# A change to a kernel

A Trainium2 kernel in Tile. Each change is traced through the code before it is run; then its result is given, and at the end why.

## The inputs

From the reference program:

~~~python
D_MODEL = 1024
BATCH = 1
SEQ = 1024
DEPTH = 2
N_A_LAYERS = DEPTH // 2
N_B_LAYERS = DEPTH - N_A_LAYERS
M_EXPAND = 2
M_D_INNER = M_EXPAND * D_MODEL
M_HEADDIM = 64
M_HEADS = M_D_INNER // M_HEADDIM
M_GROUPS = 4
M_D_STATE = 128
M_D_CONV = 4
M_CHUNK = 128
M_CONV_DIM = M_D_INNER + 2 * M_GROUPS * M_D_STATE
M_IN_DIM = 2 * M_D_INNER + 2 * M_GROUPS * M_D_STATE + M_HEADS
SB_HEAD_DIM = 64
SB_HEADS = D_MODEL // SB_HEAD_DIM
SB_WIDTH = SB_HEADS * SB_HEAD_DIM
SB_BLOCK = 128
EPS = 1e-6
kernel_name = 'yoco_mamba2_stickbreaking_adaln'
_drawn_inputs = setup_inputs
def setup_inputs(seed: int = 0) -> dict:
    key = jax.random.key(seed)
    ks = jax.random.split(key, 24)
    f32 = jnp.float32
    def nrm(k, shape, fan_in, mult=1.0):
        return jax.random.normal(k, shape, f32) * (mult * fan_in ** -0.5)
    def gain(k, shape):
        return 1.0 + 0.05 * jax.random.normal(k, shape, f32)
    def small(k, shape):
        return 0.01 * jax.random.normal(k, shape, f32)
    x = jax.random.normal(ks[0], (BATCH, SEQ, D_MODEL), f32)
    c = jax.random.normal(ks[1], (BATCH, D_MODEL), f32)
    ada_w = nrm(ks[2], (DEPTH, D_MODEL, 3 * D_MODEL), D_MODEL, 0.5)
    ada_b = small(ks[3], (DEPTH, 3 * D_MODEL))
    norm_g = gain(ks[4], (DEPTH, D_MODEL))
    m_in_w = nrm(ks[5], (N_A_LAYERS, D_MODEL, M_IN_DIM), D_MODEL)
    m_conv_w = nrm(ks[6], (N_A_LAYERS, M_D_CONV, M_CONV_DIM), M_D_CONV)
    m_conv_b = small(ks[7], (N_A_LAYERS, M_CONV_DIM))
    dt0 = jnp.exp(jax.random.uniform(ks[8], (N_A_LAYERS, M_HEADS), f32,
                                     np.log(1e-3).astype(np.float32), np.log(1e-1).astype(np.float32)))
    m_dt_bias = dt0 + jnp.log(-jnp.expm1(-dt0))
    m_a_log = jnp.log(jax.random.uniform(ks[9], (N_A_LAYERS, M_HEADS), f32, 1.0, 16.0))
    m_d = 1.0 + 0.1 * jax.random.normal(ks[10], (N_A_LAYERS, M_HEADS), f32)
    m_norm_g = gain(ks[11], (N_A_LAYERS, M_D_INNER))
    m_out_w = nrm(ks[12], (N_A_LAYERS, M_D_INNER, D_MODEL), M_D_INNER)
    kv_ada_w = nrm(ks[13], (D_MODEL, 2 * D_MODEL), D_MODEL, 0.5)
    kv_ada_b = small(ks[14], (2 * D_MODEL,))
    kv_norm_g = gain(ks[15], (D_MODEL,))
    kv_w = nrm(ks[16], (D_MODEL, 2 * SB_WIDTH), D_MODEL)
    sb_in_w = nrm(ks[17], (N_B_LAYERS, D_MODEL, 2 * SB_WIDTH), D_MODEL)
    sb_out_w = nrm(ks[18], (N_B_LAYERS, SB_WIDTH, D_MODEL), SB_WIDTH)
    final_g = gain(ks[19], (D_MODEL,))
    return {'x': x, 'c': c, 'ada_w': ada_w, 'ada_b': ada_b, 'norm_g': norm_g,
            'm_in_w': m_in_w, 'm_conv_w': m_conv_w, 'm_conv_b': m_conv_b,
            'm_dt_bias': m_dt_bias, 'm_a_log': m_a_log, 'm_d': m_d,
            'm_norm_g': m_norm_g, 'm_out_w': m_out_w,
            'kv_ada_w': kv_ada_w, 'kv_ada_b': kv_ada_b, 'kv_norm_g': kv_norm_g, 'kv_w': kv_w,
            'sb_in_w': sb_in_w, 'sb_out_w': sb_out_w, 'final_g': final_g}
def setup_inputs(seed=0):
    import zlib
    import numpy as np
    out = dict(_drawn_inputs(seed))
    spreads = {}
    factors = {'ada_b': 4.536,
     'm_conv_b': 8.0,
     'm_d': 2.99,
     'm_norm_g': 3.998,
     'kv_ada_b': 8.0,
     'kv_norm_g': 7.829}
    for name, (base, spread) in spreads.items():
        noise = np.random.default_rng([zlib.crc32(name.encode()), seed]).standard_normal(out[name].shape)
        drawn = base * np.exp(spread * noise) if base else spread * noise
        out[name] = __import__('jax').numpy.asarray(drawn.astype(out[name].dtype))
    for name, factor in factors.items():
        out[name] = (out[name] * factor).astype(out[name].dtype)
    return out
~~~

## The kernel

This version passes the check below. Parts that the changes do not touch are left out, as marked.

~~~python
from contextlib import ExitStack
import numpy as np
import concourse.bacc as _bacc
import concourse.bass as bass
import concourse.tile as _tile
from concourse import mybir
from concourse._compat import with_exitstack
from concourse.bass_utils import run_bass_kernel_spmd as _run
from concourse.masks import make_identity
F32 = mybir.dt.float32
F32R = mybir.dt.float32r
AF = mybir.ActivationFunctionType
ALU = mybir.AluOpType
PSUM = bass.MemoryType.PSUM
DRAM = bass.MemoryType.DRAM
P = 128
D = 1024
T = 1024
ND = D // P
NH = 2
HT = T // NH
DI = 2048
G = 4
HPG = 8
NC_ = T // P
CPH = HT // P
EPS = 1e-6
LAG = 3
AVD = 1
NPRE = 5
ADAP = 4
VEC = {}
_o = 0
for _n, _w in (("b_sh0", 8), ("b_sc0", 8), ("b_ga0", 8), ("b_kvsh", 8), ("b_kvsc", 8),
               ("b_sh1", 8), ("b_sc1", 8), ("b_ga1", 8), ("g0", 8), ("g1", 8), ("gkv", 8),
               ("gfin", 8), ("gm", 16), ("cw", 96), ("cb", 24), ("dsk", 16), ("dtb", 32),
               ("alog", 32)):
    VEC[_n] = (_o, _w)
    _o += _w
NV = _o
def f(ap):
    return ap.bitcast(F32)
@with_exitstack
def tile_trunk(ctx, tc, xT, c, vec, ada0, adar, wxbc, wwave, wdt, wz, wmo, wk, wv, wq, wqz, wso, out):
    nc = tc.nc
    V, S, Q, E, Y = nc.vector, nc.scalar, nc.gpsimd, nc.tensor, nc.sync
    def pool(es, name, bufs=1, **kw):
        return es.enter_context(tc.tile_pool(name=name, bufs=bufs, reuse_waits="tile", **kw))
    const = pool(ctx, "const")
    ident = const.tile([P, P], F32, name="ident")
    make_identity(nc, ident)
    ones = const.tile([P, P], F32, name="ones")
    Q.memset(ones, 1.0)
    epsb = const.tile([P, 1], F32, name="epsb")
    Q.memset(epsb, EPS)
    vt = const.tile([P, NV], F32, name="vt")
    def vv(n, i=None, m=1):
        o, w = VEC[n]
        if i is None:
            return vt[:, o:o + w]
        return vt[:, o + i:o + i + m]
    c_d = tc.dram_tile([8, P], F32, name="c_d")
    xs_d = [tc.dram_tile([6, P, T], F32, name=f"xs_d{g}") for g in range(G)]
    ac_d = tc.dram_tile([NC_ * 32, P], F32, name="ac_d")
    ea_d = tc.dram_tile([NC_ * 32, P], F32, name="ea_d")
    ys_d = [[tc.dram_tile([4, P, HT], F32, name=f"ys_d{g}_{hf}") for hf in range(NH)] for g in range(G)]
    x1_d = [[tc.dram_tile([P, HT], F32, name=f"x1_d{d}_{hf}") for hf in range(NH)] for d in range(ND)]
    kh_d = [tc.dram_tile([P, T], F32, name=f"kh_d{p}") for p in range(8)]
    kl_d = [tc.dram_tile([P, T], F32, name=f"kl_d{p}") for p in range(8)]
    vs_d = [tc.dram_tile([4, P, 8, 256], F32, name=f"vs_d{c}") for c in range(2)]
    gs_d = [[tc.dram_tile([P, HT], F32, name=f"gs_d{p}_{hf}") for hf in range(NH)] for p in range(8)]
    mod = const.tile([P, 8, 8], F32, name="mod")
    SH0, SC0, GA0, KSH, KSC, SH1, SC1, GA1 = range(8)
    act = pool(ctx, "act", bufs=32)
    pmm = pool(ctx, "pmm", bufs=2, space=PSUM)
    wp = {}
    def weight_pools(es, n, nr, nw):
        wp["r"] = pool(es, f"wraw{n}", bufs=nr)
        wp["h"] = pool(es, f"whp{n}", bufs=nw)
        wp["l"] = pool(es, f"wlp{n}", bufs=nw)
    esw = ctx.enter_context(ExitStack())
    weight_pools(esw, 0, 2, 2)
    esy = esw.enter_context(ExitStack())
    pdt = pool(esy, "pdtv")
    dtv, wdv, acv, eev, nac = [pdt.tile([P, NC_, 32], F32, name=n)
                               for n in ("dtv", "wdv", "acv", "eev", "nac")]
    def xi(m):
        return (m // 4, m % 4) if m < 16 else (m % 4, 4 + (m - 16) // 4)
    def act_tile(name):
        return act.tile([P, HT], F32R, tag="a", name=name)
    def mm_tile(name):
        return pmm.tile([P, HT], F32, tag="mm", name=name)
    def load_w(src, name, shape=(8, P), parts=1, pin=False):
        r = wp["r"].tile([P, *shape], F32, tag="r", name="r" + name)
        Y.dma_start(out=r, in_=src)
        h = wp["h"].tile([P, *shape], F32R, tag="h", name="h" + name)
        l = wp["l"].tile([P, *shape], F32R, tag="l", name="l" + name)
        n = shape[0] // parts
        for i in range(0, shape[0], n):
# ... lines 100 to 102 left out
            V.tensor_tensor(out=l[:, i:i + n, :], in0=r[:, i:i + n, :], in1=f(h[:, i:i + n, :]),
                            op=ALU.subtract)
        return h, l
    def mm3(ps, wh, wl, xh, xl, first, last):
        E.matmul(ps, wh, xh, start=first, stop=False)
        E.matmul(ps, wh, xl, start=False, stop=False)
        E.matmul(ps, wl, xh, start=False, stop=last)
    def mm3r(ps, xh, xl, wh, wl, first, last):
        E.matmul(ps, xh, wh, start=first, stop=False)
        E.matmul(ps, xh, wl, start=False, stop=False)
        E.matmul(ps, xl, wh, start=False, stop=last)
    def inv_rms(ps, r, t, n):
        S.activation(r, ps, AF.Ln, bias=epsb, scale=1.0 / n)
        S.activation(r, r, AF.Exp, scale=-0.5)
        refine(ps, r, t, n)
    def refine(ps, r, t, n):
        V.scalar_tensor_tensor(out=t, in0=r, scalar=-0.5 / n, in1=r, op0=ALU.mult, op1=ALU.mult)
        V.scalar_tensor_tensor(out=t, in0=ps, scalar=n * EPS, in1=t, op0=ALU.add, op1=ALU.mult)
        V.scalar_tensor_tensor(out=r, in0=t, scalar=1.5, in1=r, op0=ALU.add, op1=ALU.mult)
    def modulate(tp, x, rb, s, b, hi, lo, name):
        hx = tp.tile([P, HT], F32, tag="hx", name="hx" + name)
        V.scalar_tensor_tensor(out=hx, in0=x, scalar=s, in1=rb, op0=ALU.mult, op1=ALU.mult)
        S.activation(hi, hx, AF.Identity, bias=b)
        V.scalar_tensor_tensor(out=lo, in0=hx, scalar=b, in1=f(hi), op0=ALU.add, op1=ALU.subtract)
    h0 = [[None] * NH for _ in range(ND)]
    with ExitStack() as es:
        pp = pool(es, "pp1", bufs=3, space=PSUM)
        pcr = pool(es, "pcr")
        crow = pcr.tile([P, D], F32, name="crow")
        c8 = pcr.tile([8, P], F32, name="c8")
        Y.dma_start(out=c8, in_=c)
        S.activation(c8, c8, AF.Silu)
        tc.keep_in_program_order(S.preload_act_table_set("natural_log_exp_and_others"))
        tri = pcr.tile([P, P], F32, name="tri")
        Q.affine_select(out=tri, in_=ones, pattern=[[1, P]], compare_op=ALU.is_ge, fill=0.0, base=0,
                        channel_multiplier=-1)
# ... lines 139 to 142 left out
        ET = mybir.EngineType
        ms = es0.enter_context(ExitStack())
        ms.enter_context(tc.manual_schedule(engines={ET.PE, ET.Activation, ET.Pool, ET.DVE}))
        xt = [[px.tile([P, HT], F32, name=f"x{d}_{hf}") for hf in range(NH)] for d in range(ND)]
        def load_x(hf, ds):
            for d in ds:
                Y.dma_start(out=xt[d][hf], in_=xT[d, :, hf * HT:(hf + 1) * HT])
        load_x(0, range(4))
        Y.dma_start(out=c_d, in_=c8)
        load_x(0, range(4, ND))
        Y.dma_start(out=crow, in_=c_d.rearrange("j p -> (j p)").partition_broadcast(P))
        NW = 3
        a0s, wws = [], []
        for d in range(ND):
            a0 = pada.tile([P, 2, D], F32, tag="a0", name=f"a0_{d}", bufs=4)
            Y.dma_start(out=a0, in_=ada0[d])
            ww = pada.tile([P, NW, P], F32, tag="ww", name=f"ww{d}", bufs=3)
# ... lines 160 to 165 left out
        rbs = [px.tile([P, HT], F32, name=f"rbx{hf}") for hf in range(NH)]
# ... lines 167 to 169 left out
        def squares(hf, *ds):
            for d in ds:
                sq = [tp.tile([P, HT], F32, tag="sq", name=f"sq{d}_{hf}_{i}", bufs=6) for i in range(2)]
                for i in range(2):
                    S.activation(sq[i], xt[d + i][hf], AF.Square)
                sqp[d, hf] = sq
        def square_add(hf, *ds):
            for d in ds:
                V.tensor_tensor(out=sqp[d, hf][0], in0=sqp[d, hf][0], in1=sqp[d, hf][1], op=ALU.add)
        def square_sum(hf, *ds):
            for d in ds:
                E.matmul(sps[hf], ones, sqp[d, hf][0], start=d == 0, stop=d == ND - 2)
        def rms(hf):
            inv_rms(sps[hf], rbs[hf], tp.tile([P, HT], F32, tag="rt", name=f"rt{hf}"), D)
        def gemv(d):
            for i, m in enumerate((SH0, SC0)):
                a = a0s[d][:, i, :]
                V.scalar_tensor_tensor(out=a, in0=a, scalar=1.0, in1=crow, op0=ALU.mult, op1=ALU.mult,
                                       accum_out=mod[:, m, d:d + 1])
        def split_w(d, eng):
            wh = pada.tile([P, NW, P], F32R, tag="wwh", name=f"wwh{d}", bufs=4)
            wl = pada.tile([P, NW, P], F32R, tag="wwl", name=f"wwl{d}", bufs=4)
            S.copy(wh, wws[d])
            eng.tensor_tensor(out=wl, in0=wws[d], in1=f(wh), op=ALU.subtract)
            whl[d] = wh, wl
        def load_dt():
            raw = wp["r"].tile([P, 8, 32], F32, tag="r", name="rdt")
            Y.dma_start(out=raw, in_=wdt)
            wd = wp["h"].tile([P, 8, 64], F32R, tag="h", name="hdt")
            S.copy(wd[:, :, 0:32], raw)
            V.tensor_tensor(out=wd[:, :, 32:64], in0=raw, in1=f(wd[:, :, 0:32]), op=ALU.subtract)
            return wd
        def bias(d):
            S.activation(mod[:, SC0, d:d + 1], mod[:, SC0, d:d + 1], AF.Identity, scale=vv("g0", d),
                         bias=vv("b_sc0", d))
            S.activation(mod[:, SH0, d:d + 1], mod[:, SH0, d:d + 1], AF.Identity, bias=vv("b_sh0", d))
        def scaled(d, hf):
            Q.tensor_tensor(out=xt[d][hf], in0=xt[d][hf], in1=rbs[hf], op=ALU.mult)
        hxs = {}
        def high(d, hf):
            hx = tp.tile([P, HT], F32, tag="hx", name=f"hx0_{d}_{hf}", bufs=3)
            S.activation(hx, xt[d][hf], AF.Identity, bias=mod[:, SH0, d:d + 1],
                         scale=mod[:, SC0, d:d + 1])
            h0[d][hf] = (act_tile(f"h0h{d}_{hf}"), act_tile(f"h0l{d}_{hf}"))
            S.copy(h0[d][hf][0], hx)
            hxs[d, hf] = hx
        def low(d, hf):
            hi, lo = h0[d][hf]
            V.tensor_tensor(out=lo, in0=hxs.pop((d, hf)), in1=f(hi), op=ALU.subtract)
        def wave_mm(d, hf):
            for m in range(NW):
                mm3(wave[m][:, hf * HT:(hf + 1) * HT], whl[d][0][:, m, :], whl[d][1][:, m, :],
                    *h0[d][hf], d == 0, d == ND - 1)
        wave = [pp.tile([P, T], F32, tag="pr", name=f"prw{m}") for m in range(NW)]
# ... lines 224 to 230 left out
        V.scalar_tensor_tensor(out=vv("b_sc0"), in0=vv("b_sc0"), scalar=1.0, in1=vv("g0"), op0=ALU.add,
                               op1=ALU.mult)
# ... lines 233 to 284 left out
        def conv(m, ps):
            ac = pc.tile([P, T], F32, tag="cv", name=f"cv{m}")
            S.activation(ac, ps, AF.Identity, bias=vv("cb", m), scale=vv("cw", m * 4 + 3))
            for i in range(1, 4):
                V.scalar_tensor_tensor(out=ac[:, i:], in0=ps[:, :T - i], scalar=vv("cw", m * 4 + 3 - i),
                                       in1=ac[:, i:], op0=ALU.mult, op1=ALU.add)
            sv = pc.tile([P, T], F32, tag="sv", name=f"sv{m}")
            S.activation(sv, ac, AF.Silu)
            Y.dma_start(out=xs_d[xi(m)[0]][xi(m)[1]], in_=sv)
        def ada_rest(i):
            dst = mod[:, (GA0, KSH, KSC, SH1, SC1, GA1)[i], :]
            for d in range(ND):
                r = pada.tile([P, D], F32, tag="ar", name=f"ar{i}_{d}", bufs=3)
                Y.dma_start(out=r, in_=adar[i, d])
                if d % ADAP == ADAP - 1:
                    Q.tensor_tensor(out=r, in0=r, in1=crow, op=ALU.mult)
                    S.activation(r, r, AF.Identity, accum_out=dst[:, d:d + 1])
                else:
                    V.scalar_tensor_tensor(out=r, in0=r, scalar=1.0, in1=crow, op0=ALU.mult,
                                           op1=ALU.mult, accum_out=dst[:, d:d + 1])
            bn, gn = ((GA0, "b_ga0", None), (KSH, "b_kvsh", None), (KSC, "b_kvsc", "gkv"),
                      (SH1, "b_sh1", None), (SC1, "b_sc1", "g1"), (GA1, "b_ga1", None))[i][1:]
            if gn is None:
                V.tensor_tensor(out=dst, in0=dst, in1=vv(bn), op=ALU.add)
            else:
                V.scalar_tensor_tensor(out=dst, in0=dst, scalar=1.0, in1=vv(bn), op0=ALU.add,
                                       op1=ALU.add)
                V.tensor_tensor(out=dst, in0=dst, in1=vv(gn), op=ALU.mult)
        def do_dt():
            sb = px.tile([64, T], F32, tag="sq", name="dtsb")
# ... lines 315 to 325 left out
            def tl(n):
                return px.tile(sh, F32, tag="dt" + n, name="dt" + n)
# ... lines 328 to 334 left out
            q = tl("q")
            V.tensor_scalar(out=q, in0=e, scalar1=2.0, scalar2=None, op0=ALU.add)
            V.reciprocal(out=q, in_=q)
            V.tensor_tensor(out=e, in0=e, in1=q, op=ALU.mult)
            z2 = tl("z2")
            V.tensor_tensor(out=z2, in0=e, in1=e, op=ALU.mult)
            V.tensor_scalar(out=q, in0=z2, scalar1=1.0 / 17, scalar2=None, op0=ALU.mult)
            for n in (15, 13, 11, 9, 7, 5, 3):
                V.scalar_tensor_tensor(out=q, in0=q, scalar=1.0 / n, in1=z2, op0=ALU.add, op1=ALU.mult)
            V.scalar_tensor_tensor(out=q, in0=q, scalar=1.0, in1=e, op0=ALU.add, op1=ALU.mult)
            V.tensor_scalar(out=u, in0=u, scalar1=0.0, scalar2=None, op0=ALU.max)
            V.scalar_tensor_tensor(out=dtv, in0=q, scalar=2.0, in1=u, op0=ALU.mult, op1=ALU.add)
            an = px.tile([P, 32], F32, name="an")
            S.activation(an, vv("alog"), AF.Exp)
            a = tl("a")
            V.scalar_tensor_tensor(out=a, in0=dtv, scalar=-1.0, in1=an.unsqueeze(1).to_broadcast(sh),
                                   op0=ALU.mult, op1=ALU.mult)
            pa = mm_tile("pacum")
            a2 = a.rearrange("p c h -> p (c h)")
            E.matmul(pa[:, 0:256], tri, a2, start=True, stop=True)
            E.matmul(pa[:, 256:512], ones, a2, start=True, stop=True)
            V.tensor_copy(acv.rearrange("p c h -> p (c h)"), pa[:, 0:256])
            V.tensor_tensor(out=a2, in0=pa[:, 256:512], in1=acv.rearrange("p c h -> p (c h)"),
                            op=ALU.subtract)
            S.activation(eev.rearrange("p c h -> p (c h)"), pa[:, 256:512], AF.Exp)
            S.activation(a, a, AF.Exp)
            V.tensor_tensor(out=wdv, in0=a, in1=dtv, op=ALU.mult)
            V.tensor_scalar(out=nac, in0=acv, scalar1=-1.0, scalar2=None, op0=ALU.mult)
            pt2 = mm_tile("ptac")
            act2 = px.tile([P, 2, P], F32, name="act2")
            eat2 = px.tile([P, 2, P], F32, name="eat2")
            for i in range(2):
                E.transpose(pt2[:, i * P:(i + 1) * P],
                            acv.rearrange("p c h -> p (c h)")[:, i * P:(i + 1) * P], ident)
            V.tensor_copy(act2.rearrange("p a b -> p (a b)"), pt2[:, 0:256])
            S.activation(eat2.rearrange("p a b -> p (a b)"), pt2[:, 0:256], AF.Exp)
# ... lines 371 to 373 left out
        for g in range(G):
            order += [4 * g, 4 * g + 1, 4 * g + 2, 4 * g + 3, 16 + g, 20 + g]
        todo = [m for m in order if m >= NW]
        do_dt()
        for m in range(NW):
            raw = pc.tile([P, T], F32, tag="rw", name=f"rw{m}", bufs=2)
            S.copy(raw, wave[m])
            conv(m, raw)
        for n, m in enumerate(todo):
            wh, wl = wnext if n == 0 else load_w(wxbc[m], f"x{m}")
            ps = pp.tile([P, T], F32, tag="pr", name=f"pr{m}")
            for k in range(ND):
                for hf in range(NH):
                    mm3(ps[:, hf * HT:(hf + 1) * HT], wh[:, k, :], wl[:, k, :], *h0[k][hf],
                        k == 0, k == ND - 1)
            conv(m, ps)
            if n >= 3 and n % 3 == 0 and n // 3 <= 6:
                ada_rest(n // 3 - 1)
    pyr = pool(esy, "pyr", bufs=3)
    pxa = pool(esy, "pxa")
    with ExitStack() as es:
        ms = es.enter_context(ExitStack())
        ms.enter_context(tc.manual_schedule(engines={mybir.EngineType.PE}))
        py = pool(es, "p2y", bufs=2)
        pst = pool(es, "p2s")
        pq = pool(es, "p2q", bufs=2)
        pw = pool(es, "p2w", bufs=2)
        ppt = pool(es, "p2t", space=PSUM)
        def zproj(g, hf, j, dst):
            wh, wl = load_w(wz[4 * g + j], f"z{g}_{hf}_{j}")
            ps = mm_tile(f"pz{g}_{hf}_{j}")
            for k in range(ND):
                mm3(ps, wh[:, k, :], wl[:, k, :], *h0[k][hf], k == 0, k == ND - 1)
                if k == ND - 1:
                    S.copy(dst, ps)
                yield
        def load_g(g, hf):
            n = f"{g}_{hf}"
            hs = slice(hf * HT, (hf + 1) * HT)
            xg = pw.tile([P, 4, HT], F32, tag="xg", name="xg" + n)
            Y.dma_start(out=xg, in_=xs_d[g][0:4, :, hs].rearrange("j p t -> p j t"))
            bt = pq.tile([P, HT], F32, tag="bt", name="bt" + n, bufs=1)
            Y.dma_start(out=bt, in_=xs_d[g][4, :, hs])
            ct = pq.tile([P, HT], F32, tag="ct", name="ct" + n)
            Y.dma_start(out=ct, in_=xs_d[g][5, :, hs])
            sz = pw.tile([P, 4, HT], F32, tag="sz", name="sz" + n)
            y = py.tile([P, 4, HT], F32, tag="y", name="y" + n)
            return dict(g=g, hf=hf, xg=xg, bt=bt, ct=ct, sz=sz, y=y)
        st = [pst.tile([P, 512], F32, name=f"st{g}") for g in range(G)]
        def chunk_a(u, c):
            g, xg, bt, ct = u["g"], u["xg"], u["bt"], u["ct"]
            n = f"{g}_{c}"
            h0_ = HPG * g
            hsl = slice(h0_, h0_ + HPG)
            cs = slice((c % CPH) * P, (c % CPH + 1) * P)
            sh3 = [P, HPG, P]
            r0 = c * 32 + h0_
            lm = pq.tile(sh3, F32, tag="lm", name="lm" + n, bufs=3)
            Y.dma_start(out=lm, in_=ac_d[r0:r0 + 8, :].rearrange("h t -> (h t)").partition_broadcast(P)
                        .rearrange("p (h t) -> p h t", t=P))
            eb = pq.tile([P, 4, P], F32, tag="eb", name="eb" + n, bufs=1)
            ev = ea_d[r0:r0 + 8, :].rearrange("(j a) t -> a j t", a=2)
            for a in range(2):
                Y.dma_start(out=eb[64 * a:64 * a + 64], in_=ev[a].partition_broadcast(64))
            Q.affine_select(out=lm, in_=lm, pattern=[[0, HPG], [1, P]], compare_op=ALU.is_ge,
                            fill=-1e30, base=0, channel_multiplier=-1)
            for h in range(HPG):
                S.activation(lm[:, h, :], lm[:, h, :], AF.Exp, bias=nac[:, c, h0_ + h:h0_ + h + 1])
            px = ppt.tile([P, 512], F32, tag="px", name="px" + n)
            for j in range(4):
                E.transpose(px[:, j * P:(j + 1) * P], xg[:, j, cs], ident)
            pb = ppt.tile([P, 2 * P], F32, tag="pb", name="pb" + n)
            E.transpose(pb[:, 0:P], bt[:, cs], ident)
            E.matmul(pb[:, P:], bt[:, cs], ct[:, cs], start=True, stop=True)
            px3 = px.rearrange("p (h k) -> p h k", k=64)
            xd = pq.tile([P, HPG, 64], F32, tag="xd", name="xd" + n)
            V.tensor_tensor(out=xd, in0=px3, op=ALU.mult,
                            in1=dtv[:, c, hsl].unsqueeze(2).to_broadcast([P, HPG, 64]))
            V.tensor_tensor(out=lm, in0=pb[:, P:].unsqueeze(1).to_broadcast(sh3), in1=lm, op=ALU.mult)
            return xd, px3, pb, lm, eb
        def chunk_c(u, c, px3, pb):
            g = u["g"]
            n = f"{g}_{c}"
            sp = {}
            if c < NC_ - 1:
                xw = py.tile([P, HPG, 64], F32, tag="xw", name="xw" + n, bufs=1)
                V.tensor_tensor(out=xw, in0=px3, op=ALU.mult,
                                in1=wdv[:, c, HPG * g:HPG * g + HPG].unsqueeze(2)
                                .to_broadcast([P, HPG, 64]))
                xw = xw.rearrange("p h k -> p (h k)")
                xh = py.tile([P, 512], F32R, tag="xwh", name="xwh" + n, bufs=1)
                xl = py.tile([P, 512], F32R, tag="xwl", name="xwl" + n, bufs=1)
                S.copy(xh, xw)
                Q.tensor_tensor(out=xl, in0=xw, in1=f(xh), op=ALU.subtract)
                sp["xw"] = xh, xl
                bh, bl = [py.tile([P, P], F32R, tag=m, name=m + n, bufs=1) for m in ("bsh", "bsl")]
                S.copy(bh, pb[:, 0:P])
                V.tensor_tensor(out=bl, in0=pb[:, 0:P], in1=f(bh), op=ALU.subtract)
                sp["bs"] = bh, bl
            return sp
        def chunk_b(u, c, sp, xd, px3, pb, lm, eb):
            g = u["g"]
            n = f"{g}_{c}"
            hsl = slice(HPG * g, HPG * g + HPG)
            cs = slice((c % CPH) * P, (c % CPH + 1) * P)
            ysl = u["y"][:, :, cs]
            if c < NC_ - 1:
                ps = ppt.tile([P, 512], F32, tag="ps", name="ps" + n)
                mm3(ps, *sp["bs"], *sp["xw"], True, True)
            if c > 0:
                yo = ppt.tile([P, 4, P], F32, tag="yo", name="yo" + n)
                for j in range(4):
                    E.matmul(yo[:, j, :], st[g][:, j * P:(j + 1) * P], u["ct"][:, cs], start=True,
                             stop=True)
                V.tensor_tensor(out=eb, in0=yo, in1=eb, op=ALU.mult)
            if c < NC_ - 1:
                if c == 0:
                    S.copy(st[g], ps)
                else:
                    s3 = st[g].rearrange("p (h k) -> p h k", k=64)
                    Q.tensor_tensor(out=s3, in0=s3, op=ALU.mult,
                                    in1=eev[:, c, hsl].unsqueeze(2).to_broadcast([P, HPG, 64]))
                    V.tensor_tensor(out=st[g], in0=ps, in1=st[g], op=ALU.add)
            yd = ppt.tile([P, 4, P], F32, tag="yd", name="yd" + n)
            for h in range(HPG):
                E.matmul(yd[64 * (h % 2):64 * (h % 2) + 64, h // 2, :], xd[:, h, :], lm[:, h, :],
                         start=True, stop=True)
            if c == 0:
                V.tensor_copy(ysl, yd)
            else:
                V.tensor_tensor(out=ysl, in0=yd, in1=eb, op=ALU.add)
        def gate(u, last):
            g, hf, xg, sz, y = u["g"], u["hf"], u["xg"], u["sz"], u["y"]
            n = f"{g}_{hf}"
            S.activation(sz, sz, AF.Silu)
            tc.keep_in_program_order(S.preload_act_table_set("natural_log_exp_and_others"))
            eng = V if last else Q
            sq = py.tile([P, HT], F32, tag="sq", name=f"sq{n}", bufs=1)
            for j in range(4):
                V.scalar_tensor_tensor(out=y[:, j, :], in0=xg[:, j, :], scalar=vv("dsk", 4 * g + j),
                                       in1=y[:, j, :], op0=ALU.mult, op1=ALU.add)
                eng.tensor_tensor(out=y[:, j, :], in0=y[:, j, :], in1=sz[:, j, :], op=ALU.mult)
                if j == 0:
                    S.activation(sq, y[:, 0, :], AF.Square)
                else:
                    sj = py.tile([P, HT], F32, tag="sq2", name=f"sq{n}_{j}")
                    S.activation(sj, y[:, j, :], AF.Square)
                    V.tensor_tensor(out=sq, in0=sq, in1=sj, op=ALU.add)
            return sq
        def norm_store(u, sq):
            g, hf, y = u["g"], u["hf"], u["y"]
            n = f"{g}_{hf}"
            hs = slice(hf * HT, (hf + 1) * HT)
            ps = ppt.tile([P, HT], F32, tag="rs", name="rs" + n)
            E.matmul(ps, ones, sq, start=True, stop=True)
            r = py.tile([P, HT], F32, tag="rb", name="rb" + n, bufs=1)
            inv_rms(ps, r, py.tile([P, HT], F32, tag="sq2", name="rt" + n), 512)
            for j in range(4):
                V.scalar_tensor_tensor(out=y[:, j, :], in0=y[:, j, :], scalar=vv("gm", 4 * g + j), in1=r,
                                       op0=ALU.mult, op1=ALU.mult)
                Y.dma_start(out=ys_d[g][hf][j], in_=y[:, j, :])
        units = [load_g(0, 0)]
        for j in range(4):
            if j == 2:
                stage = chunk_a(units[0], 0)
            for _ in zproj(0, 0, j, units[0]["sz"][:, j, :]):
                pass
        todo = [(i, cc) for i in range(2 * G) for cc in range(CPH)]
        sq = None
        sp = chunk_c(units[0], 0, *stage[1:3])
        for n, (i, cc) in enumerate(todo):
            u = units[i]
            c = u["hf"] * CPH + cc
            if cc == 0 and i + 1 < 2 * G:
                units.append(load_g((i + 1) % G, (i + 1) // G))
            z = iter(())
            if i + 1 < 2 * G:
                v = units[i + 1]
                z = zproj(v["g"], v["hf"], cc, v["sz"][:, cc, :])
            for _ in range(3):
                next(z, None)
            cur = stage
            if n + 1 < len(todo):
                i2, c2 = todo[n + 1]
                nxt = units[i2], units[i2]["hf"] * CPH + c2
                stage = chunk_a(*nxt)
            for _ in range(3):
                next(z, None)
            if cc == 2 and i > 0:
                norm_store(units[i - 1], sq)
            chunk_b(u, c, sp, *cur)
            if n + 1 < len(todo):
                sp = chunk_c(*nxt, *stage[1:3])
            for _ in z:
                pass
            if cc == CPH - 1:
                sq = gate(u, n == len(todo) - 1)
        ms.close()
        norm_store(units[-1], sq)
    with ExitStack() as es:
        bact = pool(es, "bact", bufs=16)
        px1 = pool(es, "px1")
        tp = pool(es, "tp3", bufs=2)
        pp = pool(es, "pp3", space=PSUM)
        def b_tile(name):
            return bact.tile([P, HT], F32R, tag="b", name=name)
        def load_y(hf):
            hs = slice(hf * HT, (hf + 1) * HT)
            yy = []
            for k in range(16):
                mk = b_tile if hf == 1 and k < 8 else act_tile
                yy.append((mk(f"yh{k}_{hf}"), mk(f"yl{k}_{hf}")))
            for k in range(16):
                hi, lo = yy[k]
                r = pyr.tile([P, HT], F32, tag="yr", name=f"yr{k}_{hf}")
                Y.dma_start(out=r, in_=ys_d[k // 4][hf][k % 4])
                S.copy(hi, r)
                V.tensor_tensor(out=lo, in0=r, in1=f(hi), op=ALU.subtract)
            return yy
        x1 = [[None] * NH for _ in range(ND)]
        hk = [[None] * NH for _ in range(ND)]
        h1 = [[None] * NH for _ in range(ND)]
        rb = [None] * NH
        ynext = load_y(0)
        for hf in range(NH):
            hs = slice(hf * HT, (hf + 1) * HT)
            yy = ynext
            sqs = pxa.tile([P, HT], F32, tag="sqs", name=f"sqs1_{hf}")
            for d in range(ND):
                xr = (pxa if hf == 0 and d < 2 else px1).tile([P, HT], F32, name=f"x1_{d}_{hf}")
                x1[d][hf] = xr
                Y.dma_start(out=xr, in_=xT[d, :, hs])
                ps = mm_tile(f"po{d}_{hf}")
                for kh in range(2):
                    wh, wl = load_w(wmo[kh, d], f"o{d}_{hf}_{kh}")
                    for k in range(8):
                        mm3(ps, wh[:, k, :], wl[:, k, :], *yy[kh * 8 + k], kh + k == 0, kh * 8 + k == 15)
                V.scalar_tensor_tensor(out=x1[d][hf], in0=ps, scalar=mod[:, GA0, d:d + 1], in1=xr,
                                       op0=ALU.mult, op1=ALU.add)
                Y.dma_start(out=x1_d[d][hf], in_=x1[d][hf])
                if d == 0:
                    S.activation(sqs, x1[d][hf], AF.Square)
                else:
                    sq = tp.tile([P, HT], F32, tag="hx", name=f"sq1_{d}_{hf}")
                    S.activation(sq, x1[d][hf], AF.Square)
                    Q.tensor_tensor(out=sqs, in0=sqs, in1=sq, op=ALU.add)
            if hf == 0:
                ynext = load_y(1)
            ps = pp.tile([P, HT], F32, tag="ss", name=f"ss1_{hf}")
            E.matmul(ps, ones, sqs, start=True, stop=True)
            rb[hf] = px1.tile([P, HT], F32, name=f"rb1_{hf}")
            inv_rms(ps, rb[hf], tp.tile([P, HT], F32, tag="hx", name=f"rt1_{hf}"), D)
            mk = act_tile if hf == 0 else b_tile
            for d in range(ND):
                hk[d][hf] = (mk(f"hkh{d}_{hf}"), mk(f"hkl{d}_{hf}"))
                modulate(tp, x1[d][hf], rb[hf], mod[:, KSC, d:d + 1], mod[:, KSH, d:d + 1], *hk[d][hf],
                         f"k_{d}_{hf}")
        for hf in range(NH):
            hs = slice(hf * HT, (hf + 1) * HT)
            for m in range(8):
                wh, wl = load_w(wk[m], f"k{m}_{hf}")
                ps = mm_tile(f"pk{m}_{hf}")
                for k in range(ND):
                    mm3(ps, wh[:, k, :], wl[:, k, :], *hk[k][hf], k == 0, k == ND - 1)
                kh = tp.tile([P, HT], F32R, tag="kh", name=f"kh{m}_{hf}")
                kl = tp.tile([P, HT], F32R, tag="kl", name=f"kl{m}_{hf}")
                S.copy(kh, ps)
                V.tensor_tensor(out=kl, in0=ps, in1=f(kh), op=ALU.subtract)
                Y.dma_start(out=kh_d[m][:, hs], in_=f(kh))
                Y.dma_start(out=kl_d[m][:, hs], in_=f(kl))
            for ch in range(2):
                ps = [pp.tile([P, 512], F32, tag=f"v{s}", name=f"pv{s}_{ch}_{hf}") for s in range(4)]
                for kp in range(4):
                    wh, wl = load_w(wv[ch, kp], f"v{kp}_{ch}_{hf}", (2, 512))
                    for kk in range(2):
                        k = kp * 2 + kk
# ... lines 650 to 653 left out
                for s in range(4):
                    vt_ = tp.tile([P, 4, 256], F32R, tag="vs", name=f"vs{s}_{ch}_{hf}")
# ... lines 656 to 658 left out
                    for a, (oh, ol) in enumerate(((0, 64), (192, 128))):
                        V.tensor_tensor(out=vt_[:, :, ol:ol + 64], in0=pv[:, :, a, :],
                                        in1=f(vt_[:, :, oh:oh + 64]), op=ALU.subtract)
                    Y.dma_start(out=vs_d[ch][:, :, hf * 4 + s, :].rearrange("q p k -> p q k"),
                                in_=f(vt_))
            if hf == 0:
                for h2 in range(NH):
                    for d in range(ND):
                        h1[d][h2] = (act_tile(f"h1h{d}_{h2}"), act_tile(f"h1l{d}_{h2}"))
                        modulate(tp, x1[d][h2], rb[h2], mod[:, SC1, d:d + 1], mod[:, SH1, d:d + 1],
                                 *h1[d][h2], f"1_{d}_{h2}")
    esw.close()
    weight_pools(ctx, 1, 2, 2)
    pg = pool(ctx, "pg", bufs=2)
    gg, x2p, part = [{}, {}], [], {}
    def split_g(hf, k, g):
        hi, lo = act_tile(f"gh{k}_{hf}"), act_tile(f"gl{k}_{hf}")
        S.copy(hi, g)
        V.tensor_tensor(out=lo, in0=g, in1=f(hi), op=ALU.subtract)
        gg[hf][k] = hi, lo
    def load_gs(hf, k):
        r = pg.tile([P, HT], F32, tag="gr", name=f"gr{k}_{hf}")
        Y.dma_start(out=r, in_=gs_d[k][hf])
        split_g(hf, k, r)
    with ExitStack() as es:
        pa = pool(es, "p5", bufs=2)
        pp = pool(es, "pp5", bufs=2, space=PSUM)
        def qproj(p):
            wh, wl = load_w(wq[p], f"q{p}", parts=4)
            qs[p] = [pa.tile([P, T], F32R, tag=f"q{a}", name=f"q{a}_{p}") for a in range(2)]
            for hf in (1, 0):
                hs = slice(hf * HT, (hf + 1) * HT)
                ps = mm_tile(f"pq{p}_{hf}")
                for k in range(ND):
                    mm3(ps, wh[:, k, :], wl[:, k, :], *h1[k][hf], k == 0, k == ND - 1)
                    if k == ND - 1:
                        for a in range(2):
                            S.copy(qs[p][a][0:64, hs], ps[64 * a:64 * a + 64])
                        for a in range(2):
                            V.tensor_tensor(out=qs[p][a][64:128, hs], in0=ps[64 * a:64 * a + 64],
                                            in1=f(qs[p][a][0:64, hs]), op=ALU.subtract)
                    yield
        def zproj1(p):
            wh, wl = load_w(wqz[p], f"qz{p}", parts=4)
            szs[p] = [None] * NH
            for hf in (1, 0):
                sz = pa.tile([P, HT], F32, tag="sz", name=f"qsz{p}_{hf}")
                szs[p][hf] = sz
                ps = mm_tile(f"pqz{p}_{hf}")
                for k in range(ND):
                    mm3(ps, wh[:, k, :], wl[:, k, :], *h1[k][hf], k == 0, k == ND - 1)
                    if k == ND - 1:
                        S.activation(sz, ps, AF.Sigmoid)
                        V.tensor_tensor(out=sz, in0=ps, in1=sz, op=ALU.mult)
                    yield
        def oproj(d):
            if d < NPRE:
                t = pg.tile([P, HT], F32, tag="x2", name=f"x2_{d}", bufs=NPRE)
                Y.dma_start(out=t, in_=x1_d[d][1])
                x2p.append(t)
            wh, wl = load_w(wso[d], f"so{d}", parts=4)
            ps = mm_tile(f"pso{d}")
            for k in range(7):
                mm3(ps, wh[:, k, :], wl[:, k, :], *gg[1][k], k == 0, k == 6 and d < NPRE)
                if k == 6 and d < NPRE:
                    V.scalar_tensor_tensor(out=t, in0=ps, scalar=mod[:, GA1, d:d + 1], in1=t,
                                           op0=ALU.mult, op1=ALU.add)
                yield
            part[d] = ps, wh, wl
        def load_head(p, a):
            kd = pa.tile([P, 2, T], F32R, tag="kd", name=f"kd{p}_{a}")
            ra = slice(64 * a, 64 * a + 64)
            for b in range(2):
                Y.dma_start(out=f(kd[0:64, b, :]), in_=(kl_d if b else kh_d)[p][ra])
                Y.dma_start(out=f(kd[64:128, b, :]), in_=(kh_d if b else kl_d)[p][ra])
            vv_ = pa.tile([P, 8, P], F32R, tag="vv", name=f"vv{p}_{a}")
            Y.dma_start(out=f(vv_), in_=vs_d[p // 4][p % 4, :, :, a * P:(a + 1) * P])
            return kd, vv_
        def scores(p, a, i):
# ... lines 738 to 743 left out
            kp = pa.tile([P, m + 1], F32, tag="kp" + bt, name="kp" + n)
            be = pa.tile([P, m], F32, tag="be" + bt, name="be" + n)
            cs = (slice(0, w // 2), slice(w // 2, w)) if big else (slice(0, w),)
            ps = [pp.tile([P, HT], F32, tag="sc", name=f"sc{n}_{c}", bufs=2)[:, 0:x.stop - x.start]
# ... lines 748 to 763 left out
        def transposes(p, a, i, be, ah, al):
            n = f"{p}_{a}_{i}"
            tc_ = slice((i % 2) * P, (i % 2 + 1) * P)
            for b0 in range(0, i + 1, 4):
                m = min(4, i + 1 - b0)
                ps = pp.tile([P, 4, P], F32, tag="at", name=f"at{n}_{b0}", bufs=3)
                for j in range(m):
                    E.transpose(ps[:, j, :], be[:, (b0 + j) * P:(b0 + j + 1) * P], ident)
                hi, lo = ah[b0 // 4][:, 0:m, tc_], al[b0 // 4][:, 0:m, tc_]
                S.copy(hi, ps[:, 0:m, :])
                V.tensor_tensor(out=lo, in0=ps[:, 0:m, :], in1=f(hi), op=ALU.subtract)
        def av(p, a, t, ah, al):
            n = f"{p}_{a}_{t}"
            vv_, g = heads[p, a][1], gs[p]
            ps = pp.tile([P, 256], F32, tag="av", name="av" + n, bufs=1)
# ... lines 779 to 786 left out
            tmp = pa.tile([P, 256], F32, tag="ot", name="ot" + n)
            S.copy(tmp[mr], ps[orr])
            V.tensor_tensor(out=g[mr, t * 256:(t + 1) * 256], in0=ps[mr], in1=tmp[mr], op=ALU.add)
            if a == 1 and t in (1, 2):
                hf = t // 2
                hs = slice(hf * HT, (hf + 1) * HT)
                V.tensor_tensor(out=g[:, hs], in0=g[:, hs], in1=szs[p][hf], op=ALU.mult)
                if p < 7:
                    Y.dma_start(out=gs_d[p][hf], in_=g[:, hs])
                else:
                    split_g(hf, p, g[:, hs])
        es.enter_context(tc.manual_schedule(engines={mybir.EngineType.PE}))
        qs, szs, heads, gs = {}, {}, {}, {}
        for _ in qproj(0):
            pass
        heads[0, 0] = load_head(0, 0)
        def filler():
            for p in range(8):
                if p < 7:
                    yield from qproj(p + 1)
                yield from zproj1(p)
            for k in range(7):
                load_gs(1, k)
            for d in range(NPRE + 1):
                yield from oproj(d)
        fl = filler()
        for _ in range(8):
            next(fl)
        steps = [(p, a, i) for p in range(8) for a in range(2)
                 for i in (6, 7, 0, 1, 4, 5, 2, 3)]
        live, rows, ready = {}, {}, []
        for n in range(len(steps) + LAG + AVD):
# ... lines 819 to 821 left out
            if 0 <= m < len(steps):
                p, a, i = steps[m]
                t = i // 2
                if i % 2 == 0:
                    rows[p, a, t] = [[pa.tile([P, 4, 256], F32R, tag=tg, name=f"{tg}{p}_{a}_{t}_{b}", bufs=3)
# ... lines 827 to 830 left out
            for _ in range((rate + 1) // 2):
                next(fl, None)
            for r in now:
                av(*r[1])
            if n < len(steps):
                p, a, i = steps[n]
                if n % 8 == 0:
                    if a == 0:
                        gs[p] = pa.tile([P, T], F32, tag="g", name=f"g{p}", bufs=1)
                    m = n // 8 + 1
                    if m < 16:
                        heads[m // 2, m % 2] = load_head(m // 2, m % 2)
                live[n] = scores(p, a, i)
            for _ in range(rate // 2):
                next(fl, None)
        for _ in fl:
            pass
    with ExitStack() as es:
        pw = pool(es, "p6w")
        pf = pool(es, "p6", bufs=2)
        pp = pool(es, "pp6", bufs=2, space=PSUM)
        wos = {}
        def keep_w(d):
            r = wp["r"].tile([P, 8, P], F32, tag="r", name=f"rs{d}")
            Y.dma_start(out=r, in_=wso[d])
            h = pw.tile([P, 8, P], F32R, name=f"hs{d}")
            l = pw.tile([P, 8, P], F32R, name=f"ls{d}")
            S.copy(h, r)
            V.tensor_tensor(out=l, in0=r, in1=f(h), op=ALU.subtract)
            wos[d] = h, l
        def finish(hf, c0, c1, ds, x2, r):
            for d, t in zip(ds, x2):
                V.scalar_tensor_tensor(out=t, in0=t, scalar=vv("gfin", d), in1=r, op0=ALU.mult,
                                       op1=ALU.mult)
                Y.dma_start(out=out[d, :, hf * HT + c0:hf * HT + c1], in_=t)
                yield
        keep_w(NPRE + 1)
        keep_w(7)
        w7 = load_w(wso[:, :, 7, :].rearrange("d p c -> p d c"), "s7")
        done = iter(())
        for hf, c0, c1, ds in ((1, 0, 512, (0, 5, 1, 2, 3, 4, 6, 7)), (0, 0, 256, (6, 7, 0, 1, 2, 3, 4, 5)),
                               (0, 256, 512, (6, 7, 0, 1, 2, 3, 4, 5))):
            w = c1 - c0
            last = hf == 0 and c0 > 0
            n = f"{hf}_{c0}"
            sh = [P, w]
            sqs = pf.tile(sh, F32, tag="sqs", name="sqs2_" + n)
            pss = pp.tile([P, HT], F32, tag="ss", name="ss2_" + n)[:, 0:w]
            x2 = []
            if hf == 0:
                x2t = pf.tile([P, 8, w], F32, tag="x2q", name="x2_" + n)
            for i, d in enumerate(ds):
# ... lines 883 to 886 left out
                else:
                    t = pf.tile(sh, F32, tag=f"x2_{d}", name=f"x2_{d}", bufs=1)
                if hf == 0 or d >= NPRE:
                    Y.dma_start(out=t, in_=x1_d[d][hf][:, c0:c1])
                if hf == 1 and d == NPRE:
                    ps = part[d][0]
                elif hf == 1:
                    ps = mm_tile(f"ps{d}_{n}")
                else:
                    ps = pp.tile([P, HT], F32, tag="pq", name=f"ps{d}_{n}", bufs=4)[:, 0:w]
                if hf == 1 and d < NPRE:
                    mm3(ps, w7[0][:, d, :], w7[1][:, d, :], *gg[1][7], True, True)
                elif hf == 1 and d == NPRE:
                    mm3(ps, part[d][1][:, 7, :], part[d][2][:, 7, :], *gg[1][7], False, True)
                else:
                    if d not in wos:
                        keep_w(d)
                    wh, wl = wos[d]
                    for k in range(ND):
                        h, l = gg[hf][k]
                        mm3(ps, wh[:, k, :], wl[:, k, :], h[:, c0:c1], l[:, c0:c1], k == 0, k == ND - 1)
                V.scalar_tensor_tensor(out=t, in0=ps, scalar=mod[:, GA1, d:d + 1], in1=t, op0=ALU.mult,
                                       op1=ALU.add)
                x2.append(t)
                if i == 0:
                    S.activation(sqs, t, AF.Square)
                else:
                    sq = pf.tile(sh, F32, tag="sq", name=f"sq2_{d}_{n}")
# ... lines 915 to 926 left out
            r = pf.tile(sh, F32, tag="rb", name="rb2_" + n)
            inv_rms(pss, r, pf.tile(sh, F32, tag="sq", name="rt2_" + n), D)
            done = finish(hf, c0, c1, ds, x2, r)
        for eng, i0, i1 in ((Q, 0, 2), (V, 2, 5), (V, 5, 8)):
# ... lines 931 to 935 left out
def _col_tiles(w):
    k, m = w.shape
    return np.ascontiguousarray(w.reshape(k // P, P, m // P, P).transpose(2, 1, 0, 3))
# ... lines 939 to 941 left out
    def cols(v):
        return v.reshape(-1, P).T
# ... lines 944 to 949 left out
    vec = np.zeros((P, NV), np.float32)
# ... lines 951 to 971 left out
    a["wz"] = _col_tiles(w_in[:, :DI])
    a["wmo"] = con(_col_tiles(m_out_w[0]).reshape(8, P, 2, 8, P).transpose(2, 0, 1, 3, 4))
    a["wk"] = _col_tiles(kv_w[:, :D])
    a["wv"] = con(kv_w[:, D:].reshape(4, 2, P, 2, 512).transpose(3, 0, 2, 1, 4))
    a["wq"] = _col_tiles(sb_in_w[0][:, :D])
    a["wqz"] = _col_tiles(sb_in_w[0][:, D:])
    a["wso"] = _col_tiles(sb_out_w[0])
    return a
ORDER = ["xT", "c", "vec", "ada0", "adar", "wxbc", "wwave", "wdt", "wz", "wmo", "wk", "wv", "wq", "wqz",
         "wso"]
def kernel(**inputs):
    arrays = layout(**{k: np.asarray(v) for k, v in inputs.items()})
    nc = _bacc.Bacc("TRN2", target_bir_lowering=False, num_devices=1)
    args = [nc.dram_tensor(n, arrays[n].shape, mybir.dt.from_np(arrays[n].dtype),
                           kind="ExternalInput").ap() for n in ORDER]
    out = nc.dram_tensor("out", (ND, P, T), F32, kind="ExternalOutput").ap()
    with _tile.TileContext(nc, schedule_with_timeline_sim=True) as tc:
        tile_trunk(tc, *args, out)
    r = _run(nc, [arrays], core_ids=[0])
    o = np.asarray(r.results[0]["out"]).reshape(D, T)
    return np.ascontiguousarray(o.T)[None]
~~~

## The check

Each version is built for the chip and then run in the instruction-level simulator with its race detector on. The run must end, and the outputs must be finite and agree with the reference within bounds. A version can fail by a data race, a semaphore race, a deadlock, NaN or inf, wrong values, a read of memory that it has not written, or a refusal by the build. The simulator fills memory that was never written with NaN and refuses most reads of bytes that still belong to an earlier tile. Tile gives a tile its slot at its first write; tiles of one tag take their slots in the order in which the code first writes them, while other ready work may be reordered; a deadlock over slots is found when the kernel is built.

## Change 1, to the kernel above

~~~diff
--- before.py
+++ after.py
@@ -28,6 +28,7 @@
 LAG = 3
 AVD = 1
 NPRE = 5
+GST = 1
 ADAP = 4
 VEC = {}
 _o = 0
@@ -41,7 +42,8 @@
 def f(ap):
     return ap.bitcast(F32)
 @with_exitstack
-def tile_trunk(ctx, tc, xT, c, vec, ada0, adar, wxbc, wwave, wdt, wz, wmo, wk, wv, wq, wqz, wso, out):
+def tile_trunk(ctx, tc, xT, c, vec, ada0, adar, wxbc, wwave, wdt, wz, wmo, wk, wv, wq, wqz, wso, out,
+               dbg=None):
     nc = tc.nc
     V, S, Q, E, Y = nc.vector, nc.scalar, nc.gpsimd, nc.tensor, nc.sync
     def pool(es, name, bufs=1, **kw):
@@ -389,11 +391,20 @@
             conv(m, ps)
             if n >= 3 and n % 3 == 0 and n // 3 <= 6:
                 ada_rest(n // 3 - 1)
+    if dbg and "xs" in dbg:
+        for m in range(24):
+            Y.dma_start(out=dbg["xs"][m], in_=xs_d[xi(m)[0]][xi(m)[1]])
+        Y.dma_start(out=dbg["dt"], in_=dtv)
+        Y.dma_start(out=dbg["ac"], in_=acv)
+        Y.dma_start(out=dbg["wd"], in_=wdv)
+        Y.dma_start(out=dbg["mod"], in_=mod)
+    if dbg and dbg.get("stop") == 1:
+        return
     pyr = pool(esy, "pyr", bufs=3)
     pxa = pool(esy, "pxa")
     with ExitStack() as es:
         ms = es.enter_context(ExitStack())
-        ms.enter_context(tc.manual_schedule(engines={mybir.EngineType.PE}))
+        ms.enter_context(tc.manual_schedule(engines={mybir.EngineType.PE, mybir.EngineType.Pool}))
         py = pool(es, "p2y", bufs=2)
         pst = pool(es, "p2s")
         pq = pool(es, "p2q", bufs=2)
@@ -464,7 +475,7 @@
                 xh = py.tile([P, 512], F32R, tag="xwh", name="xwh" + n, bufs=1)
                 xl = py.tile([P, 512], F32R, tag="xwl", name="xwl" + n, bufs=1)
                 S.copy(xh, xw)
-                Q.tensor_tensor(out=xl, in0=xw, in1=f(xh), op=ALU.subtract)
+                (V if c % 4 == 3 else Q).tensor_tensor(out=xl, in0=xw, in1=f(xh), op=ALU.subtract)
                 sp["xw"] = xh, xl
                 bh, bl = [py.tile([P, P], F32R, tag=m, name=m + n, bufs=1) for m in ("bsh", "bsl")]
                 S.copy(bh, pb[:, 0:P])
@@ -508,7 +519,7 @@
             S.activation(sz, sz, AF.Silu)
             tc.keep_in_program_order(S.preload_act_table_set("natural_log_exp_and_others"))
             eng = V if last else Q
-            sq = py.tile([P, HT], F32, tag="sq", name=f"sq{n}", bufs=1)
+            sq = u["sq"] = py.tile([P, HT], F32, tag="sq", name=f"sq{n}", bufs=1)
             for j in range(4):
                 V.scalar_tensor_tensor(out=y[:, j, :], in0=xg[:, j, :], scalar=vv("dsk", 4 * g + j),
                                        in1=y[:, j, :], op0=ALU.mult, op1=ALU.add)
@@ -519,8 +530,10 @@
                     sj = py.tile([P, HT], F32, tag="sq2", name=f"sq{n}_{j}")
                     S.activation(sj, y[:, j, :], AF.Square)
                     V.tensor_tensor(out=sq, in0=sq, in1=sj, op=ALU.add)
-            return sq
-        def norm_store(u, sq):
+                if j % GST == GST - 1:
+                    yield
+        def norm_store(u):
+            sq = u["sq"]
             g, hf, y = u["g"], u["hf"], u["y"]
             n = f"{g}_{hf}"
             hs = slice(hf * HT, (hf + 1) * HT)
@@ -539,7 +552,7 @@
             for _ in zproj(0, 0, j, units[0]["sz"][:, j, :]):
                 pass
         todo = [(i, cc) for i in range(2 * G) for cc in range(CPH)]
-        sq = None
+        gt = iter(())
         sp = chunk_c(units[0], 0, *stage[1:3])
         for n, (i, cc) in enumerate(todo):
             u = units[i]
@@ -560,16 +573,25 @@
             for _ in range(3):
                 next(z, None)
             if cc == 2 and i > 0:
-                norm_store(units[i - 1], sq)
+                norm_store(units[i - 1])
             chunk_b(u, c, sp, *cur)
             if n + 1 < len(todo):
                 sp = chunk_c(*nxt, *stage[1:3])
             for _ in z:
                 pass
             if cc == CPH - 1:
-                sq = gate(u, n == len(todo) - 1)
+                gt = gate(u, n == len(todo) - 1)
+            next(gt, None)
         ms.close()
-        norm_store(units[-1], sq)
+        for _ in gt:
+            pass
+        norm_store(units[-1])
+    if dbg and "ys" in dbg:
+        for k in range(16):
+            for hf in range(2):
+                Y.dma_start(out=dbg["ys"][k, :, hf * HT:(hf + 1) * HT], in_=ys_d[k // 4][hf][k % 4])
+    if dbg and dbg.get("stop") == 2:
+        return
     with ExitStack() as es:
         bact = pool(es, "bact", bufs=16)
         px1 = pool(es, "px1")
@@ -628,6 +650,12 @@
                 hk[d][hf] = (mk(f"hkh{d}_{hf}"), mk(f"hkl{d}_{hf}"))
                 modulate(tp, x1[d][hf], rb[hf], mod[:, KSC, d:d + 1], mod[:, KSH, d:d + 1], *hk[d][hf],
                          f"k_{d}_{hf}")
+        if dbg and "x1" in dbg:
+            for k in range(8):
+                for hf in range(2):
+                    Y.dma_start(out=dbg["x1"][k, :, hf * HT:(hf + 1) * HT], in_=x1_d[k][hf])
+        if dbg and dbg.get("stop") == 3:
+            return
         for hf in range(NH):
             hs = slice(hf * HT, (hf + 1) * HT)
             for m in range(8):
@@ -667,6 +695,13 @@
                         h1[d][h2] = (act_tile(f"h1h{d}_{h2}"), act_tile(f"h1l{d}_{h2}"))
                         modulate(tp, x1[d][h2], rb[h2], mod[:, SC1, d:d + 1], mod[:, SH1, d:d + 1],
                                  *h1[d][h2], f"1_{d}_{h2}")
+        if dbg and "kd" in dbg:
+            for k in range(8):
+                Y.dma_start(out=dbg["kd"][k, 0], in_=kh_d[k])
+                Y.dma_start(out=dbg["kl"][k], in_=kl_d[k])
+                Y.dma_start(out=dbg["vs"][k], in_=vs_d[k // 4][k % 4])
+        if dbg and dbg.get("stop") == 4:
+            return
     esw.close()
     weight_pools(ctx, 1, 2, 2)
     pg = pool(ctx, "pg", bufs=2)
@@ -845,6 +880,12 @@
                 next(fl, None)
         for _ in fl:
             pass
+        if dbg and "gs" in dbg:
+            for k in range(8):
+                for hf in range(2):
+                    Y.dma_start(out=dbg["gs"][k, :, hf * HT:(hf + 1) * HT], in_=gs_d[k][hf])
+        if dbg and dbg.get("stop") == 5:
+            return
     with ExitStack() as es:
         pw = pool(es, "p6w")
         pf = pool(es, "p6", bufs=2)
~~~

### Trace

1. Hunks in order.
 - `GST = 1`: a new constant, read only in `gate`.
 - `dbg=None`: a new argument. The caller runs `tile_trunk(tc, *args, out)`, so it stays None.
 - Debug DMAs and early returns after phases 1 to 5, all under `if dbg and ...`.
 - Phase 2 `manual_schedule`: Pool joins PE, so Pool also runs in program order there.
 - `chunk_c`: the `xl` subtract goes to V when `c % 4 == 3`, else Q. Tiles `xwh`, `xwl`, `xw`.
 - `gate`: becomes a generator with `u["sq"]` and a yield after each `j`. Tiles `y`, `xg`, `sz`, `sq`, `sq2`.
 - `norm_store(u)`: takes `sq` from `u`.
 - Main loop: `gt = gate(...)` at `cc == 3`, and `next(gt, None)` at the end of every iteration. After `ms.close()` the rest is drained.

2. Debug hunks. `dbg` is None, so every `if dbg` is false and no DMA or return is traced. These add nothing to the run.

3. `(V if c % 4 == 3 else Q).tensor_tensor(out=xl, in0=xw, in1=f(xh), ...)`. The operands are SBUF tiles `[P, 512]`, and both engines reach SBUF. Both inputs start at partition 0, so no quadrant mismatch arises. `xw` is written by V and `xh` by `S.copy`, both just above. With `CPH = 4`, the chunks concerned are c = 3 and c = 7, and c = 7 is excluded by `if c < NC_ - 1`. The operand check closes here.

4. Does the name `sq` exist before `norm_store` reads it? `u["sq"]` is set in the generator body, so only once `next` has run. At n = 3 (i = 0, cc = 3), `gt = gate(units[0], False)` is followed by `next(gt, None)`, which runs Silu, allocates `sq` and does j = 0. `norm_store(units[0])` comes at n = 6. The key is there, so no KeyError occurs.

5. How far has the gate got by then? Hand run for unit 0:
 - n = 3 (cc = 3): j = 0, then `yield`, since `0 % 1 == 0`.
 - n = 4 (unit 1, cc = 0): j = 1 at the end of the iteration.
 - n = 5 (cc = 1): j = 2 at the end.
 - n = 6 (cc = 2): `norm_store(units[0])` is called in the middle of the body. `next(gt, None)` for j = 3 is at the end.
 So `norm_store` precedes j = 3 in program order. `E.matmul(ps, ones, sq, ...)` sums only three of the four squares, and `y[:, 3, :]` is scaled and stored to `ys_d[0][0][3]` without its D term and without its multiply by `sz`. The late j = 3 changes only SBUF after the store, with Tile's tracked dependencies keeping that order. The same happens for units 0 to 6. Only unit 7 is drained before its `norm_store`. If the kernel runs, one quarter of the Mamba output rows for seven units is wrong, and the norm of the others as well. That is a value fault on every schedule, if execution is reached.

6. Do the slots still turn over? The pool `pw` has `bufs=2`, with tags `xg` and `sz`. Unit 2's tiles reuse unit 0's slots. `load_g` for unit 2 is called at n = 4, and `zproj` for unit 2 writes `sz` through `S.copy(dst, ps)`, emitted when k = 7 is reached:
 - n = 4: copy of `pz` j = 0 into `sz` of unit 2. This is the first write of that tile, so it needs the slot of unit 0's `sz`.
 - n = 5: copy for j = 1.
 - n = 6: copy for j = 2.
 Unit 0's `sz` is last read by `eng.tensor_tensor(out=y[:, j, :], in0=y[:, j, :], in1=sz[:, j, :], ...)` with j = 3, traced at the end of n = 6. The slot is free only after that Pool instruction. Before the change all four reads were traced at n = 3, ahead of `load_g(2)`.

7. A wait on a later-traced instruction is not yet a deadlock, since Activation and SP are outside the manual schedule. The question is whether the copy's delay blocks anything on which gate j = 3 depends. `pmm` has `bufs=2` on tag `mm`:
 - n = 4: `pz` for unit 2, j = 0, takes one slot. Its matmuls need no `sz`, but the reader `S.copy` waits, so this slot is held.
 - n = 5: `pz` j = 1 takes the other slot. Its copy waits too, since its destination is the same unplaced tile.
 - n = 6: `pz` j = 2 needs a third slot. Its first matmul (k = 0) comes from the opening `for _ in range(3): next(z, None)`.
 The PE is in program order through `manual_schedule`, so no PE instruction of n = 6 passes that matmul until the j = 0 copy is done.

8. What does gate j = 3 of unit 0 need? Two independent paths:
 - Through data: its V instruction reads and rewrites `y[:, 3, :]`, which `norm_store(units[0])` at n = 6 rewrites with `in1=r`. `r` comes from `inv_rms(ps, r, ...)`, which needs `E.matmul(ps, ones, sq, ...)`. That matmul is traced after the first six `next(z)` of n = 6, hence behind the blocked `pz` matmul on PE.
 - Through Pool order: `Q.tensor_tensor(out=s3, in0=s3, ...)` in `chunk_b` at n = 6 (c = 2, g = 1) precedes gate j = 3's Pool multiply. It overwrites `st[1]`, which the `yo` matmuls of that same `chunk_b` must read first. Those matmuls are also behind the blocked `pz` matmul.

9. The cycle, closed: `pz` j = 2 matmul waits for the `mm` slot of `pz` j = 0; that slot waits for `S.copy` into unit 2's `sz`; the copy waits for unit 0's `sz` slot; the slot waits for gate j = 3 of unit 0; gate j = 3 waits for `norm_store`'s `ones` matmul; and that matmul stands behind the `pz` j = 2 matmul. Could another `sz` or `mm` slot break it? Unit 1's `sz` holds the second `pw` slot until its own gate, starting at n = 7. The `mm` tag has only two slots. Nothing breaks it.

10. Other reuse, briefly. Unit 2's `xg` DMA also waits for unit 0's `xg`, read by gate j = 3. Its first consumer is `chunk_a` at n = 7, so this joins the same stall rather than starting an earlier one. `y` of unit 2 is first written at n = 8, after unit 0's accesses. `sq` has one slot, and unit 1's is first written at n = 7, after unit 0's j = 3. `sq2` has two slots with short lives. These four need no separate finding.

11. The moved j = 3 Pool and V writes to `y` sit after the `ys_d` DMAs, and Tile generates that wait, so no race is added.

12. Weighing: the wrong values of step 5 are certain if the program runs, but the slot cycle of step 9 depends on program order on PE and on slot counts that the printed lines fix. It is met at scheduling, before any value is computed. Forecast: the build finds a deadlock over slots in phase 2, around n = 6, with wrong values behind it.

Verdict before the run: it deadlocks (chance of passing: 2 in 100).

### Result

The version deadlocked.

~~~text
DeadlockException: Deadlock detected!
Tile xg2_0_2840 (needed by I-2841, InstDMACopy from kernel.py::425) is waiting for a slot of tag 'xg' of pool 'p2w' (bufs=2); all of that tag's slots are held by xg0_0_2296, xg1_0_2469.
Tile bt2_0_2842 (needed by I-2843, InstDMACopy from kernel.py::427) is waiting for a slot of tag 'bt' of pool 'p2q' (bufs=1); all of that tag's slots are held by bt1_0_2471.
Tile ct3_0_3247 (needed by I-3248, InstDMACopy from kernel.py::429) is waiting for a slot of tag 'ct' of pool 'p2q' (bufs=2); all of that tag's slots are held by ct1_0_2473, ct2_0_2844.
Tile sz2_0_2846 (needed by I-2931, InstTensorCopy from kernel.py::419) is waiting for a slot of tag 'sz' of pool 'p2w' (bufs=2); all of that tag's slots are held by sz0_0_2302, sz1_0_2475.
Tile lm2_1_3267 (needed by I-3268, InstDMACopy from kernel.py::443) is waiting for a slot of tag 'lm' of pool 'p2q' (bufs=3); all of that tag's slots are held by lm1_2_2953, lm1_3_3049, lm2_0_3162.
Tile pz2_0_2_3039 (needed by I-3040, InstMatmult from kernel.py::109) is waiting for a slot of tag 'mm' of pool 'pmm' (bufs=2); all of that tag's slots are held by pz2_0_0_2854, pz2_0_1_2943.
Tile hz3_0_0_3253 (needed by I-3255, InstTensorCopy from kernel.py::102) is waiting for a slot of tag 'h' of pool 'whp0' (bufs=2); all of that tag's slots are held by hz2_0_2_3035, hz2_0_3_3148.
Tile eb1_3_3051 (needed by I-3052, InstDMACopy from kernel.py::448) is waiting for a slot of tag 'eb' of pool 'p2q' (bufs=1); all of that tag's slots are held by eb1_2_2955.
Tile rz3_0_2_3436 (needed by I-3437, InstDMACopy from kernel.py::97) is waiting for a slot of tag 'r' of pool 'wraw0' (bufs=2); all of that tag's slots are held by rz3_0_0_3251, rz3_0_1_3340.
If the tiles on a line above must be live at the same time, raise bufs= for their tag or give some of them another tag.
  line 1029, in kernel: with _tile.TileContext(nc, schedule_with_timeline_sim=True) as tc:
~~~

## Trying a fix

Step 9 found this fault: `sz2_0` waits while `sz0_0` and `sz1_0` hold `sz`, and `pz2_0_2` waits while `pz2_0_0` and `pz2_0_1` hold both `mm` slots. With `GST = 1`, j = 3 falls after `norm_store`; two j's per step finish the gate beforehand.

~~~diff
--- before.py
+++ after.py
@@ -29,5 +29,5 @@
 AVD = 1
 NPRE = 5
-GST = 1
+GST = 2
 ADAP = 4
 VEC = {}
~~~

Unit 0's gate now does j = 0, 1 at n = 3 and j = 2, 3 at n = 4, before `norm_store` at n = 6 and before the third `mm` request. The `sz` copy traced earlier in n = 4 still waits, but the PE can finish n = 4 and n = 5 with two `mm` slots. Squares and stores become complete for every unit. No space is added. Pool's program order remains the main risk, though its n = 4 work needs nothing behind that copy. Chance of passing: 91 in 100.

The patched version passed the check.

The pass confirms that with `GST = 2` the gate ends at n = 4, early enough for both the slots and `norm_store`. It does not confirm the wrong values of step 5, nor anything on a chip, where the patched version was not run. The patch cures the fault. It gives up the spread over four steps for one over two. Advancing `gt` twice per iteration, untested, is another place to mend.

## Why change 1 failed

A slot frees only after its tile's last access. The message shows which tiles still hold the slots, and the code shows which access is the last. An engine in manual order cannot pass an instruction that waits for a slot, so the last access must not depend on anything that the same engine has behind that instruction.

Before the change `gate` was traced whole at `cc == CPH - 1`, so its last reads of `sz` and `xg` stood in program order before `load_g` asked for the unit after next.

On a chip. The build stops while the instructions are being ordered, so no program exists and nothing reaches a chip.

The trace in hindsight. Steps 6 to 9 decided it: the `sz` slot, the two `mm` slots, PE order and the `ones` matmul.

The result settles the open point of step 12, that the slot cycle is met before any values exist. Step 5's second fault was never reached in a run. The patched version does not have it, because its gate finishes before `norm_store`. Step 8's Pool path was not needed for the cycle: the data path through `r` and `y[:, 3, :]` is enough. No step rested on a left-out line.

To carry over. When a block is turned into a generator advanced once per iteration, count which part has been traced when its consumer is called, and which tiles its last part still holds when the next unit's first writes ask for those slots under an engine in manual order.
